# A change to a kernel

A Trainium2 kernel in raw Bass for eight cores. Each change is traced through the code before it is run; then its result is given, and at the end why.

## The inputs

From the reference program:

~~~python
D_MODEL = 1024
BATCH = 8
SEQ = 8192
DEPTH = 1
DEC_BATCH = 32
DEC_SEQ = 2048
PAST_LEN = 128
MIX_WIDTH = D_MODEL
W_A = MIX_WIDTH // 2
W_B = MIX_WIDTH - W_A
HEAD_DIM = 64
N_HEADS_A = W_A // HEAD_DIM
N_HEADS_B = W_B // HEAD_DIM
CONV_A = 3
CONV_B = 31
RMS_EPS = 1e-6
LN_EPS = 1e-5
IN_COLS = 4 * W_A + 3 * W_B
SPLITS = (W_A, 2 * W_A, 3 * W_A, 4 * W_A, 4 * W_A + W_B, 4 * W_A + 2 * W_B)
kernel_name = "hybrid_gated_conv_conformer_encoder"
def setup_inputs(seed: int = 0) -> dict:
    key = jax.random.key(seed)
    ks = jax.random.split(key, 16)
    f32 = jnp.float32
    D = D_MODEL
    x_prompt = jax.random.normal(ks[0], (BATCH, SEQ, D), f32)
    x_sample = jax.random.normal(ks[1], (DEC_BATCH, DEC_SEQ, D), f32)
    c_prompt = jax.random.normal(ks[2], (BATCH, D), f32)
    c_sample = jax.random.normal(ks[3], (DEC_BATCH, D), f32)
    norm_g = 1.0 + 0.02 * jax.random.normal(ks[4], (DEPTH, D), f32)
    w_ada = jax.random.normal(ks[5], (DEPTH, D, 3 * D), f32) * (D ** -0.5)
    b_ada = 0.02 * jax.random.normal(ks[6], (DEPTH, 3 * D), f32)
    w_in = jax.random.normal(ks[7], (DEPTH, D, IN_COLS), f32) * (D ** -0.5)
    conv_a_w = jax.random.normal(ks[8], (DEPTH, CONV_A, W_A), f32) * (CONV_A ** -0.5)
    conv_b_w = jax.random.normal(ks[9], (DEPTH, CONV_B, W_B), f32) * (CONV_B ** -0.5)
    conv_b_b = 0.02 * jax.random.normal(ks[10], (DEPTH, W_B), f32)
    ln_g = 1.0 + 0.02 * jax.random.normal(ks[11], (DEPTH, W_B), f32)
    ln_b = 0.02 * jax.random.normal(ks[12], (DEPTH, W_B), f32)
    w_out = jax.random.normal(ks[13], (DEPTH, MIX_WIDTH, D), f32) * (MIX_WIDTH ** -0.5)
    final_g = 1.0 + 0.02 * jax.random.normal(ks[14], (D,), f32)
    return {"x_prompt": x_prompt, "x_sample": x_sample, "c_prompt": c_prompt, "c_sample": c_sample,
            "norm_g": norm_g, "w_ada": w_ada, "b_ada": b_ada, "w_in": w_in,
            "conv_a_w": conv_a_w, "conv_b_w": conv_b_w, "conv_b_b": conv_b_b,
            "ln_g": ln_g, "ln_b": ln_b, "w_out": w_out, "final_g": final_g}
~~~

## The kernel

This version passes the check below. Parts that the changes do not touch are left out, as marked.

~~~python
import contextlib
import numpy as np
import concourse.bass as bass
import concourse.mybir as mybir
from concourse.bass_utils import run_bass_kernel_spmd
F32 = mybir.dt.float32
BF16 = mybir.dt.bfloat16
AF = mybir.ActivationFunctionType
ALU = mybir.AluOpType
D = 1024
NT = 512
WA_ = 512
INC = 3584
KB = 31
KA = 3
RMS_EPS = 1e-6
LN_EPS = 1e-5
N_CORES = 8
# ... lines 19 to 25 stand in the diff
        self.nc = nc
        self.stack = stack
        self.sems = {}
        self.count = {}
        self.streams = {e: [] for e in self.ENGINES}
        self.waited = {e: {} for e in self.ENGINES}
# ... lines 32 to 36 left out
        self.touch = {}
# ... lines 38 to 73 left out
    def op(self, eng, fn, reads=(), writes=(), signal=True):
        self._touch(reads, writes)
        self._need(eng, self._deps(eng, reads, writes))
        self.pending[eng].append((tuple(reads), tuple(writes)))
        if signal:
            self.count[eng] += 1
            v = self.count[eng]
            sem = self.sems[eng]
            self.streams[eng].append(lambda e, fn=fn, sem=sem: fn(e).then_inc(sem, 1))
            ev = (eng, v)
            for rs, ws in self.pending[eng]:
                for b in rs:
                    self.readers.setdefault(b, []).append(ev)
                for b in ws:
                    self.lastw[b] = ev
                    self.readers[b] = []
            self.pending[eng] = []
        else:
            self.streams[eng].append(lambda e, fn=fn: fn(e))
    def dma(self, eng, fn, reads=(), writes=(), semkey=None):
        self._touch(reads, writes)
        self._sem(semkey)
        self._need(eng, self._deps(eng, reads, writes))
        self.count[semkey] += 16
        v = self.count[semkey]
        sem = self.sems[semkey]
        self.streams[eng].append(lambda e, fn=fn, sem=sem: fn(e).then_inc(sem, 16))
        ev = (semkey, v)
        for b in reads:
            self.readers.setdefault(b, []).append(ev)
        for b in writes:
            self.lastw[b] = ev
            self.readers[b] = []
        return ev
# ... lines 108 to 117 left out
class Ring:
    def __init__(self, name, bufs, tracker):
        self.name, self.bufs, self.t = name, bufs, tracker
        self.pinned = set()
    def next(self, pin=False):
        cands = [j for j in range(len(self.bufs)) if j not in self.pinned]
        j = min(cands, key=lambda j: self.t.touch.get((self.name, j), -1 + 0.001 * j))
        self.t.clock += 1
        self.t.touch[(self.name, j)] = self.t.clock
        if pin:
            self.pinned.add(j)
        return self.bufs[j], (self.name, j)
    def unpin(self, key):
        self.pinned.discard(key[1])
def build_nc(seq_tiles=SEQ_TILES):
# ... lines 133 to 135 left out
    mac_seq, mac_first, mac_last, mac_halo = [], [], [], []
    nb = 0
    for s, n in enumerate(seq_tiles):
        for t in range(n // 2):
            mac_seq.append(s)
            mac_first.append(t == 0)
            mac_last.append(t == n // 2 - 1)
            if t == n // 2 - 1:
                mac_halo.append(None)
            else:
                mac_halo.append(nb)
                nb += 1
    HC = 16 * nb
    nc = bass.Bass("TRN2", target_bir_lowering=False)
    x_d = nc.dram_tensor("x", [ntiles * NT, D], F32, kind="ExternalInput").ap()
    cT_d = nc.dram_tensor("cT", [D, nseq], F32, kind="ExternalInput").ap()
    ng_d = nc.dram_tensor("ngT", [128, 8], F32, kind="ExternalInput").ap()
    wada_d = nc.dram_tensor("w_ada", [D, 3 * D], F32, kind="ExternalInput").ap()
    badaT_d = nc.dram_tensor("b_adaT", [128, 24], F32, kind="ExternalInput").ap()
# ... lines 155 to 161 stand in the diff
    wout_d = nc.dram_tensor("w_out", [D, D], F32, kind="ExternalInput").ap()
    fg_d = nc.dram_tensor("fg", [1, D], F32, kind="ExternalInput").ap()
    y_d = nc.dram_tensor("y", [ntiles * NT, D], F32, kind="ExternalOutput").ap()
    gate_d = nc.dram_tensor("gate_scratch", [nseq, D], F32).ap()
# ... lines 166 to 172 stand in the diff
        def sb(name, shape, dt):
            return st.enter_context(nc.sbuf_tensor(name, shape, dt))
        def ps(name, shape, dt):
            return st.enter_context(nc.psum_tensor(name, shape, dt))
# ... lines 177 to 186 stand in the diff
        ga = sb("ga", [128, 4, PH, 128], BF16)
        gb = sb("gb", [128, 4, PH, 128], BF16)
        XN = Ring("xn", [sb("xn%d" % i, [128, PH, 128], BF16) for i in range(2)], T)
        BR = Ring("br", [sb("br%d" % i, [128, PH, 128], BF16) for i in range(2)], T)
        SQ = Ring("sq", [sb("sq%d" % i, [128, NT], BF16) for i in range(2)], T)
        cbb_bc = sb("cbb_bc", [128, 512], F32)
        mask = sb("mask", [128, 16], F32)
        ident = sb("ident", [128, 128], BF16)
        mhalf = sb("mhalf", [128, 8], F32)
        cT_sb = sb("cT_sb", [128, 8, nseq], F32)
        scT = sb("scT", [128, 8, 32], F32)
        ngT = sb("ngT_sb", [128, 8], F32)
        badaT = sb("badaT_sb", [128, 24], F32)
        caT = sb("caT_sb", [128, 4 * KA], F32)
        lng = sb("lng_sb", [128, 4], F32)
        lnb = sb("lnb_sb", [128, 4], F32)
        gsT = sb("gsT", [128, 8, nseq], F32)
        shT = sb("shT", [128, 8, nseq], F32)
        fg_bc = sb("fg_bc", [128, D], F32)
        gate_bc = sb("gate_bc", [128, D], F32)
        xs = sb("xs", [128, 4, D + 2], BF16)
# ... lines 208 to 214 left out
        TPT = [sb("tp%d" % i, [128, NT + 2], F32) for i in range(5)]
        TP = Ring("tp", [t[:, 0:NT] for t in TPT], T)
        WS = Ring("ws", [sb("ws%d" % i, [128, 256], F32) for i in range(3)], T)
        PB = Ring("pb", [ps("pb%d" % i, [128, NT], F32) for i in range(8)], T)
# ... lines 219 to 224 left out
        def small_load(t, d, key):
            T.dma("sync", lambda e: e.dma_start(out=t[:], in_=d), writes=[key], semkey=("ld", key))
        small_load(cT_sb, cT_d.rearrange("(k p) s -> p k s", p=128), "cT")
        identf, ifkey = TP.next(pin=True)
# ... lines 229 to 231 left out
        for xb in XB.bufs:
            T.op("vector", lambda e, xb=xb: e.memset(xb[:, D:D + 1], float(np.sqrt(RMS_EPS * D))), writes=["xeps"])
        T.op("gpsimd", lambda e: e.memset(mhalf[:], -0.5), writes=["mhalf"])
        T.op("gpsimd", lambda e: e.memset(mask[:], 0.5), writes=["mask"])
        T.op("gpsimd", lambda e: e.affine_select(out=mask[:], in_=mask[:], compare_op=ALU.is_ge, fill=0.0,
# ... lines 237 to 247 stand in the diff
            st_, keys = win_st[n % 3]
            T.dma("sync", lambda e: e.dma_start(out=st_.rearrange("p (k c) -> p k c", k=4),
                                                in_=win_d[kh * 512:(kh + 1) * 512, blk * NT:(blk + 1) * NT].rearrange("(k p) c -> p k c", p=128)),
                  writes=keys, semkey=("wl", n % 3))
        def win_round(n, eng="gpsimd"):
            blk, kh = win_order[n]
            st_, keys = win_st[n % 3]
            T.op(eng, lambda e: e.tensor_copy(out=w_in_sb[:, 4 * kh:4 * kh + 4, blk * NT:(blk + 1) * NT], in_=st_.rearrange("p (k c) -> p k c", k=4)),
                 reads=keys, writes=[("w_in", blk, kh)])
        wo_st = {}
        def wo_load(n):
            kc, c = divmod(n, 4)
            w, wkey = wo_st[n] = WS.next(pin=True)
            T.dma("sync", lambda e: e.dma_start(out=w[:], in_=wout_d[kc * 128:(kc + 1) * 128, c * 256:(c + 1) * 256]),
                  writes=[wkey], semkey=("ws", wkey[1]))
        def wx_load(kc):
            xbuf, xkey = wo_st[kc] = XB.next(pin=True)
            T.dma("sync", lambda e: e.dma_start(out=xbuf[:, 0:D], in_=wout_d[kc * 128:(kc + 1) * 128, :]), writes=[xkey], semkey=("xl", xkey[1]))
# ... lines 266 to 279 left out
        def wg_store(s, n):
            T.dma("sync", lambda e: e.dma_start(out=wg_d[s - 1][:, n * 256:(n + 1) * 256], in_=wob[:, n % 2 * 256:n % 2 * 256 + 256]),
                  reads=[("wob", n % 2), "scT"], writes=[("wg", s, n)], semkey=("wgs", n % 2))
# ... lines 283 to 289 left out
        def wg_load(s, k):
            T.dma("sync", lambda e: e.dma_start(out=w_out_sb[:, 2 * k:2 * k + 2, :].rearrange("p k c -> p (k c)"),
                                                in_=wg_d[s - 1][:, k * 2 * D:(k + 1) * 2 * D]),
                  reads=[("wg", s, n) for n in range(8 * k, 8 * k + 8)], writes=[("w_out", kc, c) for kc in (2 * k, 2 * k + 1) for c in range(4)],
                  semkey=("wgl", k))
        a_bufs = {}
        def a_load(i, subs=range(4), after=()):
            m, q = divmod(i, 2)
            for sub in subs:
                xbuf, xkey = XB.next(pin=True)
                T.dma("sync", lambda e, xbuf=xbuf, r=4 * q + sub: e.dma_start(out=xbuf[:, 0:D], in_=x_v[m, r]),
                      reads=list(after), writes=[xkey], semkey=("xl", xkey[1]))
# ... lines 302 to 322 left out
        def xbar(i, sub):
            hT = hTb[i % 2]
            T.dma("sync", lambda e: e.dma_start_transpose(out=hT[:, :, sub * 128:(sub + 1) * 128], in_=xs[:, sub, 0:D]),
                  reads=[("xs", sub)], writes=[("hTs", i % 2, sub)], semkey=("xt", i % 2, sub))
# ... lines 327 to 345 left out
        def mod_load(kc, third, pin=False, after=()):
            xbuf, xkey = XB.next(pin=pin)
            T.dma("sync", lambda e: e.dma_start(out=xbuf[:, 0:D], in_=wada_d[kc * 128:(kc + 1) * 128, third * D:(third + 1) * D]),
                  reads=list(after), writes=[xkey], semkey=("xl", xkey[1]))
# ... lines 350 to 381 left out
        mbuf, mkey = TP.next(pin=True)
        T.op("vector", lambda e: e.tensor_copy(out=mbuf[:], in_=mbank[:]), reads=[mbkey], writes=[mkey])
        PB.unpin(mbkey)
        mt, mtkey = PB.next()
        for b in range(4):
            T.op("tensor", lambda e, b=b: e.transpose(out=mt[:, b * 128:(b + 1) * 128], in_=mbuf[:, b * 128:(b + 1) * 128], identity=identf),
                 reads=[mkey, ifkey], writes=[mtkey], signal=(b == 3))
        mt5 = mt[:].rearrange("p (b t h c) -> p t h b c", b=4, t=2, h=2)
        for third, dst, dkey in ((1, gsT, "gsT"), (0, shT, "shT")):
            bias = badaT[:, third * 8:third * 8 + 8].rearrange("p (h b) -> p h b", h=2).unsqueeze(3).to_broadcast([128, 2, 4, nseq])
            T.op("vector", lambda e, third=third, dst=dst, bias=bias: e.tensor_tensor(
                out=dst[:].rearrange("p (h b) s -> p h b s", h=2), in0=mt5[:, 1 - third, :, :, 0:nseq], in1=bias, op=ALU.add),
                reads=[mtkey, "badaT"], writes=[dkey])
            if third == 1:
                T.op("vector", lambda e: e.tensor_tensor(out=gsT[:], in0=gsT[:], in1=ngT[:].unsqueeze(2).to_broadcast([128, 8, nseq]), op=ALU.mult),
                     reads=["gsT", "ngT"], writes=["gsT"])
        TP.unpin(mkey)
        TP.unpin(ifkey)
        for kc in range(8):
# ... lines 401 to 407 stand in the diff
            win_load(n + 3)
        a_load(1)
        T.dma("sync", lambda e: e.dma_start(out=wtap, in_=wt_d), writes=gbkeys, semkey=("ld", "wtap"))
        hal = []
        Vkeys = [("t1", j, 1) for j in range(4)] + ["t1h1"]
        def hTh(k):
            return t1[:, k // 2, 1, 0:3, :].rearrange("p r n -> p (r n)")[:, 192 * (k % 2):192 * (k % 2) + HC]
        def halo_load():
            for c0 in range(0, nb, 8):
                xbuf, xkey = XB.next(pin=True)
                nrow = 16 * min(8, nb - c0)
                xn, xnkey = XN.next(pin=True)
                bs = [(m, b) for m, b in enumerate(mac_halo) if b is not None and c0 <= b < c0 + 8]
                for m, b in bs:
                    T.dma("sync", lambda e, xbuf=xbuf, b=b, c0=c0, m=m: e.dma_start(
                        out=xbuf[16 * (b - c0):16 * (b - c0) + 16, 0:D], in_=x_d[(m + 1) * MT:(m + 1) * MT + 16, :]),
                        writes=[(xkey, b)] + ([xkey] if b == c0 else []), semkey=("hl", b))
                hal.append((c0, nrow, xbuf, xkey, xn[:].rearrange("p r c -> p (r c)"), xnkey, [xkey] + [(xkey, b) for m, b in bs]))
        def halo_scale():
            for c0, nrow, xbuf, xkey, xnf, xnkey, keys in hal:
                jb, jkey = TP.next()
                c = a_square(xbuf, keys, TPT[jkey[1]][:].bitcast(BF16)[:, 0:D + 1], jkey, nrow)
                a_scale(xbuf, xkey, xnf, xnkey, c, np_=nrow)
        def halo_turn():
            for k2 in range(8):
                pb, pkey = PB.next()
                pt = pb[:].bitcast(BF16)
                for n, (c0, nrow, xbuf, xkey, xnf, xnkey, keys) in enumerate(hal):
# ... lines 436 to 438 left out
            for c0, nrow, xbuf, xkey, xnf, xnkey, keys in hal:
                XN.unpin(xnkey)
            segs = {}
            for m, b in enumerate(mac_halo):
                if b is not None:
                    lo, hi = segs.get(mac_seq[m], (16 * b, 16 * b))
                    segs[mac_seq[m]] = (min(lo, 16 * b), max(hi, 16 * b + 16))
            hkeys = [("hh", kc) for kc in range(8)]
            for mt_, op in ((gsT, ALU.mult), (shT, ALU.add)):
                for s, (lo, hi) in segs.items():
                    hv = t1[:, :, 1, 0:3, :].rearrange("p j r n -> p j (r n)").rearrange("p j (k c) -> p j k c", k=2)[:, :, :, lo:hi]
# ... lines 450 to 476 stand in the diff
            T.dma("sync", lambda e: e.dma_start(out=w[:], in_=wc_d[h]), reads=[("wcd", h)], writes=[wkey], semkey=("wcl", wkey[1]))
            wc_slot[h] = (w, [wkey], wkey)
        gate_st = {}
        def gate_load(kc, after=()):
            gate_st[kc] = mod_load(kc, 2, pin=True, after=after)
        def gate_piece(kc):
            if kc == 0:
                gate_st["bank"] = PB.next(pin=True)
                gate_st["bias"] = TP.next(pin=True)
                bb, bk = gate_st["bias"]
                for q in range(4):
                    T.dma("sync", lambda e, q=q: e.dma_start(out=bb[32 * q:32 * q + nseq, 0:256], in_=bgate_d[:, q * 256:(q + 1) * 256]),
                          writes=[(bk, q)] + ([bk] if q == 0 else []), semkey=("gb", q))
            bank, bkey = gate_st["bank"]
            xbuf, xkey = gate_st[kc]
            for q in range(4):
                T.op("tensor", lambda e, q=q: e.matmul(
                    bank[32 * q:32 * q + 32, 0:256], lhsT=scT[:, kc, :], rhs=xbuf[:, q * 256:(q + 1) * 256],
                    start=(kc == 0), stop=(kc == 7), tile_position=(0, 32 * q)),
                    reads=["scT", xkey], writes=[bkey], signal=(q == 3))
            XB.unpin(xkey)
            if kc == 7:
                bb, bk = gate_st["bias"]
                for q in range(4):
# ... lines 501 to 503 left out
                    T.dma("sync", lambda e, q=q: e.dma_start(out=gate_d[:, q * 256:(q + 1) * 256], in_=bb[32 * q:32 * q + nseq, 0:256]),
                          reads=[bk, (bk, q)], writes=[("gate_d", q)], semkey=("st_gate", q))
                TP.unpin(bk)
                PB.unpin(bkey)
        def load_gate(s):
            T.dma("sync", lambda e: e.dma_start(out=gate_bc[:], in_=gate_d[s:s + 1, :].partition_broadcast(128)),
                  reads=[("gate_d", q) for q in range(4)], writes=["gate_bc"], semkey="ld_gate")
        def mm1(i, col0, n=NT):
            bank, bkey = PB.next()
            blk = col0 // NT
            if i is None:
                for kc in range(8):
                    T.op("tensor", lambda e, bank=bank, kc=kc: e.matmul(bank[:, 0:n], lhsT=w_in_sb[:, kc, col0:col0 + 128], rhs=hTh(kc),
                                                                        start=(kc == 0), stop=(kc == 7)),
                         reads=[("w_in", blk, kc // 4), ("hh", kc)] + Vkeys, writes=[bkey], signal=(kc == 7))
                return bank, bkey
            hT = hTb[i % 2]
            for kc in range(8):
                T.op("tensor", lambda e, bank=bank, kc=kc: e.matmul(bank[:, 0:n], lhsT=w_in_sb[:, kc, col0:col0 + 128], rhs=hT[:, kc, 0:n],
                                                                    start=(kc == 0), stop=(kc == 7)),
                     reads=[("w_in", blk, kc // 4), ("hT", i % 2, kc)] + ([("hTs", i % 2, sub) for sub in range(4)] if kc == 7 else []),
                     writes=[bkey], signal=(kc == 7))
            tick()
# ... lines 527 to 535 stand in the diff
                 reads=[tkey, bkey], writes=[("t1", j, q)])
        ready = set()
        def gated_rows(grp, m, q, j):
            if m == nmac - 1 and q == 1:
                return hTb[0][:, 4 * grp + j, :], ("hT", 0, 4 * grp + j)
            return (gb if grp else ga)[:, j, 4 * q:4 * q + 4, :].rearrange("p r n -> p (r n)"), ("gb" if grp else "ga", j, q)
        def ga_mul(i, j, t, tkey, bank, bkey):
            q = i % 2
            gv, gkey = gated_rows(0, i // 2, q, j)
            T.op("vector", lambda e: e.tensor_tensor(out=gv, in0=bank[:], in1=t[:], op=ALU.mult), reads=[tkey, bkey], writes=[gkey])
# ... lines 546 to 552 stand in the diff
                ga_mul(i, j, t, tkey, bank, bkey)
        half = {}
        def pair_half(kind, i, j, h):
            ba, bb_, func, scale = KIND[kind]
            bank, bkey = mm1(i, (bb_ if h else ba) * NT + j * 128)
            if h == 0:
                t, tkey = half[kind] = TP.next(pin=True)
                act_to(t, tkey, bank, bkey, func, scale)
            else:
                t, tkey = half.pop(kind)
                second(kind, i, j, t, tkey, bank, bkey)
                TP.unpin(tkey)
        def pair(kind, i, j):
            pair_half(kind, i, j, 0)
            pair_half(kind, i, j, 1)
        def pair_all(kind, i, mid=None):
            ba, bb_, func, scale = KIND[kind]
            held = []
            for j in range(4):
                bank, bkey = mm1(i, ba * NT + j * 128)
                t, tkey = TP.next(pin=True)
# ... lines 574 to 577 left out
            for j in range(4):
                bank, bkey = mm1(i, bb_ * NT + j * 128)
                t, tkey = held[j]
                second(kind, i, j, t, tkey, bank, bkey)
                TP.unpin(tkey)
        def halo_pair(kind, j):
            ba, bb_, func, scale = KIND[kind]
            if True:
                bank, bkey = mm1(None, ba * NT + j * 128, HC)
                t, tkey = TP.next()
                act_to(t, tkey, bank, bkey, func, scale, HC)
                bank2, bkey2 = mm1(None, bb_ * NT + j * 128, HC)
                if kind == "glu":
                    uh, uhkey = halo_u
                    T.op("vector", lambda e, j=j, t=t, bank2=bank2: e.scalar_tensor_tensor(
                        out=uh[:, j * HC:(j + 1) * HC].rearrange("p (s n) -> p n s", s=PH), in0=t[:, 0:HC].rearrange("p (n s) -> p n s", s=PH),
                        scalar=1.0, in1=bank2[:, 0:HC].rearrange("p (n s) -> p n s", s=PH), op0=ALU.add, op1=ALU.mult),
                        reads=[tkey, bkey2], writes=[(uhkey, j)] + ([uhkey] if j == 0 else []))
                    T.dma("sync", lambda e, j=j: e.dma_start(out=uh_d[j * 128:(j + 1) * 128],
                                                             in_=uh[:, j * HC:(j + 1) * HC].rearrange("p (s n) -> p s n", s=PH)),
                          reads=[uhkey, (uhkey, j)], writes=[("uhd", j)], semkey=("uh", j))
                else:
                    T.op("vector", lambda e, j=j, t=t, bank2=bank2: e.tensor_tensor(
                        out=t1H[:, j, :], in0=bank2[:, 0:HC].rearrange("p (b t) -> p b t", t=16)[:, :, 0],
                        in1=t[:, 0:HC].rearrange("p (b t) -> p b t", t=16)[:, :, 0], op=ALU.mult),
# ... lines 603 to 631 stand in the diff
        def tick():
            for st_ in list(lnq):
                if st_[0]() is None:
                    st_.pop(0)
                if not st_:
                    lnq.remove(st_)
        pend = {}
        zdone = set()
        def conv(m, h):
# ... lines 641 to 652 stand in the diff
            ls, lskey = LS.next(pin=True)
            if h % 2 == 0:
                pend["xn"] = []
            xb_ = pend["xn"]
# ... lines 657 to 671 stand in the diff
                T.op("vector", lambda e: e.reduce_sum(out=ls[:, 0, :], in_=o3(), axis=mybir.AxisListType.X), reads=[ob[1]], writes=[lskey])
            def centre():
                T.op("vector", lambda e: e.scalar_tensor_tensor(out=o3(), in0=bc(0), scalar=-1.0 / 64, in1=o3(), op0=ALU.mult, op1=ALU.add),
                     reads=[ob[1], lskey], writes=[ob[1]])
            def square():
                sqb.extend(SQ.next(pin=True))
                T.op("scalar", lambda e: e.activation(out=sqb[0][:], in_=ob[0], func=AF.Square, scale=0.125), reads=[ob[1]], writes=[sqb[1]])
            def var():
                T.op("vector", lambda e: e.reduce_sum(out=ls[:, 2, :], in_=sqb[0][:].rearrange("p (r c) -> p r c", r=PH), axis=mybir.AxisListType.X),
                     reads=[sqb[1], lskey], writes=[lskey])
                SQ.unpin(sqb[1])
            def scale():
                if h % 2 == 0:
                    if spare(XN) < 1:
                        return False
                    xb_.extend(XN.next(pin=True))
                xn, xnkey = xb_
                T.op("gpsimd", lambda e: e.tensor_scalar(out=ls[:, 1, :], in0=ls[:, 2, :], scalar1=LN_EPS, scalar2=0.0, op0=ALU.add, op1=ALU.add),
# ... lines 690 to 697 left out
            if h % 2 == 1:
                got = []
                def turn():
# ... lines 701 to 705 left out
                    T.dma("sync", lambda e: e.dma_start_transpose(out=br[:], in_=xn[:].rearrange("p r c -> p (r c)")),
                          reads=[xnkey, (xnkey, 0), (xnkey, 1)], writes=[brkey], semkey=("yt", brkey[1]))
# ... lines 708 to 738 left out
        def zb(i, j):
            q = i % 2
            bank, bkey = mm1(i, 3072 + j * 128)
# ... lines 742 to 762 left out
        def conv_a(m, q, j, eng="vector"):
# ... lines 764 to 773 left out
            def tap(k):
# ... lines 775 to 788 left out
        def d_load(m, q, sub):
            xbuf, xkey = XB.next(pin=True)
            T.dma("sync", lambda e: e.dma_start(out=xbuf[:, 0:D], in_=x_v[m, 4 * q + sub]), writes=[xkey], semkey=("xl", xkey[1]))
            d_bufs[(m, q, sub)] = (xbuf, xkey)
        fin = []
        def d_group(m, q, n):
            sub, h = divmod(n, 2)
            r = 4 * q + sub
            bank, bkey = PB.next()
# ... lines 798 to 821 left out
        def d_finish():
# ... lines 823 to 828 left out
            else:
                T.op("vector", lambda e: e.scalar_tensor_tensor(out=xbuf[:, 0:D], in0=xbuf[:, 0:D], scalar=rsE[:, c:c + 1], in1=fg_bc[:],
                                                                op0=ALU.mult, op1=ALU.mult),
# ... lines 832 to 834 left out
        def y_store():
            xbuf, xkey, m, r = stq.pop(0)
            T.dma("sync", lambda e: e.dma_start(out=y_v[m, r], in_=xbuf[:, 0:D]),
                  reads=[xkey], writes=[("ydram", xkey[1])], semkey=("xst", xkey[1]))
            XB.unpin(xkey)
        def last_of_seq(m):
            return mac_last[m] and m + 1 < nmac
# ... lines 842 to 845 left out
            if 1 <= n < 5:
                xbuf, xkey, c = a_bufs[n - 1]
                a_scale(xbuf, xkey, xs[:, n - 1, 0:D], ("xs", n - 1), c)
            if 2 <= n < 6 and i > 2:
                xbar(i, n - 2)
# ... lines 851 to 856 stand in the diff
            pm = m - 1
            for f in ev.get(lo - 1, ()):
                f()
            order = list(range(lo, 36))
            if i == 1:
                order = PERIOD_1
# ... lines 863 to 883 left out
        def events(i):
            m, q = divmod(i, 2)
            pm = m - 1
            nxt = i + 1 if i + 1 < ntiles else None
            last = i == ntiles - 1
            ev = {}
# ... lines 890 to 902 stand in the diff
            if q == 1:
                cg = LAST if last else CONV if i > 1 else CONV_0
                if i > 1:
# ... lines 906 to 914 stand in the diff
                for n in range(8):
                    at(24 + n, h_mod, nxt, n)
            if pm >= 0:
                for sub in range(4):
                    if last:
                        continue
                    at((-1, -1, 9, 11)[sub], d_load, pm, q, sub)
                    at(18 + 2 * sub, d_pow)
                    at(20 + 2 * sub, d_finish)
                    at(22 + 2 * sub, y_store)
                if q == 1 and last_of_seq(pm) and not last:
                    for k in range(4):
                        at(25 + 2 * k, wg_load, mac_seq[m], k)
                if q == 0:
                    for j in range(4):
                        at(2 * j, conv_a, pm, 0, j)
                        at(25 + 2 * j, conv_a, pm, 1, j)
            if last:
                for j in range(4):
                    at(32 + j, conv_a, m, 0, j)
# ... lines 935 to 957 left out
        turn_tile(1)
        for j in range(4):
            pair("glu", 1, j)
            u_store(1, j)
            if j < 3:
# ... lines 963 to 975 stand in the diff
            for j in range(4):
                halo_pair("glu", j)
        if nb:
            halo_back()
        for n in range(3, 6):
            gate_load(n)
        T.dma("sync", lambda e: e.dma_start(out=cbb_bc[:], in_=cbb_d.partition_broadcast(128)), writes=["cbb"], semkey="ld_cbb")
        T.dma("sync", lambda e: e.dma_start(out=fg_bc[:], in_=fg_d.partition_broadcast(128)), writes=["fg_bc"], semkey="ld_fg")
        if nb:
# ... lines 985 to 997 stand in the diff
        P = PERIOD_1
        for h, p, eng in ((5, 3, "vector"), (6, 4, "vector"), (7, 6, "vector")):
            at(P[p], wc_build, h, eng)
        at(P[8], lambda: TP.unpin(wt2[1]))
        for h, p in enumerate((0, 1, 2, 6, 7, 10, 11, 12)):
            at(P[p], wc_store, h)
        if ntiles > 2:
            for sub in range(4):
                at(P[sub], a_load, 2, (sub,))
            for n in range(5):
                at(P[(2, 3, 4, 5, 7)[n]], a_next, 2, n)
            for sub in range(4):
                at(P[8], xbar, 2, 3 - sub)
            for n in range(8):
                at(P[12 + n], h_mod, 2, n)
        for n in range(2, 8):
            at(P[n - 2], gate_piece, n)
        at(P[11], t1_rows1, 0)
        at(P[11], t1_rows0, 0)
        at(P[7], load_gate, 0)
# ... lines 1018 to 1069 left out
def _core_inputs(k, x_prompt, x_sample, c_prompt, c_sample, shared):
    xs4 = x_sample[4 * k:4 * k + 4].reshape(-1, D)
    x = np.concatenate([x_prompt[k], xs4], axis=0)
    cT = np.ascontiguousarray(np.concatenate([c_prompt[k][None], c_sample[4 * k:4 * k + 4]], axis=0).T)
    m = {"x": np.ascontiguousarray(x, dtype=np.float32), "cT": cT.astype(np.float32)}
# ... lines 1075 to 1089 stand in the diff
        "ngT": f(np.asarray(norm_g)[0].reshape(8, 128).T),
        "w_ada": f(np.asarray(w_ada)[0]),
        "b_adaT": f(np.asarray(b_ada)[0].reshape(24, 128).T),
        "b_gate": f(np.asarray(b_ada)[0][2 * D:].reshape(1, D).repeat(5, axis=0)),
        "w_in": f(np.asarray(w_in)[0]),
        "caT": f(np.asarray(conv_a_w)[0].reshape(KA, 4, 128).transpose(2, 1, 0).reshape(128, 4 * KA)),
        "wtap": _wtap(np.asarray(conv_b_w, dtype=np.float32)[0]),
        "cbb": f(np.asarray(conv_b_b)[0].reshape(1, 512)),
        "lngT": f(np.asarray(ln_g)[0].reshape(4, 128).T),
        "lnbT": f(np.asarray(ln_b)[0].reshape(4, 128).T),
        "w_out": f(np.asarray(w_out)[0]),
        "fg": f(np.asarray(final_g).reshape(1, D)),
    }
def kernel(x_prompt, x_sample, c_prompt, c_sample, norm_g, w_ada, b_ada, w_in,
           conv_a_w, conv_b_w, conv_b_b, ln_g, ln_b, w_out, final_g):
    x_prompt = np.asarray(x_prompt, dtype=np.float32)
    x_sample = np.asarray(x_sample, dtype=np.float32)
    c_prompt = np.asarray(c_prompt, dtype=np.float32)
    c_sample = np.asarray(c_sample, dtype=np.float32)
# ... lines 1109 to 1119 left out
~~~

## The check

Each version is built for the chip and then run in the instruction-level simulator with its race detector on. The run must end, and the outputs must be finite and agree with the reference within bounds. A version can fail by a data race, a semaphore race, a deadlock, NaN or inf, wrong values, a read of memory that it has not written, or a refusal by the build. The simulator fills memory that was never written with NaN and refuses most reads of bytes that still belong to an earlier tile.

## Change 1, to the kernel above

~~~diff
--- before.py
+++ after.py
@@ -19,7 +19,9 @@
 SEQ_TILES = (16, 4, 4, 4, 4)
 PH = 8
 MT = 1024
-SH = 5
+SH = 3
+NTP = 8 * SH * PH
+NWC = 8 * NTP
 class Tracker:
     ENGINES = ("tensor", "vector", "scalar", "gpsimd", "sync")
     def __init__(self, nc, stack):
@@ -155,7 +157,7 @@
     bgate_d = nc.dram_tensor("b_gate", [nseq, D], F32, kind="ExternalInput").ap()
     win_d = nc.dram_tensor("w_in", [D, INC], F32, kind="ExternalInput").ap()
     ca_d = nc.dram_tensor("caT", [128, 4 * KA], F32, kind="ExternalInput").ap()
-    wt_d = nc.dram_tensor("wtap", [128, 32 * SH * PH], F32, kind="ExternalInput").ap()
+    wt_d = nc.dram_tensor("wtap", [128, 8 * NTP], F32, kind="ExternalInput").ap()
     cbb_d = nc.dram_tensor("cbb", [1, 512], F32, kind="ExternalInput").ap()
     lng_d = nc.dram_tensor("lngT", [128, 4], F32, kind="ExternalInput").ap()
     lnb_d = nc.dram_tensor("lnbT", [128, 4], F32, kind="ExternalInput").ap()
@@ -166,7 +168,7 @@
     u_d = nc.dram_tensor("u_scratch", [2, 512, PH, 128], BF16).ap()
     uh_d = nc.dram_tensor("uh_scratch", [512, PH, 2 * max(nb, 1)], BF16).ap()
     wg_d = nc.dram_tensor("wg_scratch", [max(nseq - 1, 1), 128, 8 * D], BF16).ap()
-    wc_d = nc.dram_tensor("wc_scratch", [8, 128, 4 * SH * 128], BF16).ap()
+    wc_d = nc.dram_tensor("wc_scratch", [8, 128, NWC], BF16).ap()
     x_v = x_d.rearrange("(m n r) d -> m r n d", n=128, r=PH)
     y_v = y_d.rearrange("(m n r) d -> m r n d", n=128, r=PH)
     with contextlib.ExitStack() as st:
@@ -177,10 +179,11 @@
         T = Tracker(nc, st)
         w_in_sb = sb("w_in_sb", [128, 8, INC], BF16)
         w_out_sb = sb("w_out_sb", [128, 8, D], BF16)
-        WC = Ring("wc", [sb("wc%d" % i, [128, 4 * SH * 128], BF16) for i in range(2)], T)
-        V = sb("V", [128, 32, 132], BF16)
-        VH = sb("VH", [128, 32, 2 * max(nb, 1)], BF16)
-        u_sb = sb("u_sb", [128, 4, NT], BF16)
+        WC = Ring("wc", [sb("wc%d" % i, [128, NWC], BF16) for i in range(2)], T)
+        V = sb("V", [128, 48, 132], BF16)
+        VL = sb("VL", [128, 64, 2], BF16)
+        VH = sb("VH", [128, 64, 2 * max(nb, 1)], BF16)
+        u_sb = sb("u_sb", [128, 2, NT], BF16)
         t1 = sb("t1", [128, 4, 2, 6, 128], BF16)
         t1L = sb("t1L", [128, 4, 1], BF16)
         t1H = sb("t1H", [128, 4, max(nb, 1)], BF16)
@@ -237,11 +240,12 @@
                                                  base=0, pattern=[[-8, 16]], channel_multiplier=1), reads=["mask"], writes=["mask"])
         T.op("gpsimd", lambda e: e.affine_select(out=mask[:], in_=mask[:], compare_op=ALU.is_ge, fill=0.0,
                                                  base=7, pattern=[[8, 16]], channel_multiplier=-1), reads=["mask"], writes=["mask"])
+        T.op("vector", lambda e: e.tensor_tensor(out=mask[:, 0:8], in0=mask[:, 0:8], in1=mask[:, 8:16], op=ALU.add), reads=["mask"], writes=["mask"])
         T.op("vector", lambda e: e.memset(scT[:], 0.0), writes=["scT"])
         T.op("scalar", lambda e: e.activation(out=scT[:, :, 0:nseq], in_=cT_sb[:], func=AF.Silu), reads=["cT", "scT"], writes=["scT"])
         win_order = [(blk, kh) for blk in (5, 4, 0, 2, 3, 1, 6) for kh in range(2)]
         win_st = [(ga[:].rearrange("p j r n -> p (j r n)").bitcast(F32), [("ga", j, q) for j in range(4) for q in range(2)]),
-                  (V[:].rearrange("p g c -> p (g c)")[:, 0:4096].bitcast(F32), [("V", j) for j in range(4)] + ["Vl", "Vr"]),
+                  (V[:].rearrange("p g c -> p (g c)")[:, 0:4096].bitcast(F32), [(k, n) + hf for n in range(3) for k, hf in (("V", (0,)), ("V", (1,)), ("Vl", ()), ("Vr", ()))]),
                   (w_out_sb[:].rearrange("p k c -> p (k c)")[:, 0:4096].bitcast(F32), [("w_out", kc, c) for kc in range(4) for c in range(4)])]
         def win_load(n):
             blk, kh = win_order[n]
@@ -401,7 +405,7 @@
             T.op("vector", lambda e, kc=kc: e.tensor_scalar(out=hTb[0][:, kc, :], in0=hTb[0][:, kc, :], scalar1=gsT[:, kc, 0:1],
                                                             scalar2=shT[:, kc, 0:1], op0=ALU.mult, op1=ALU.add),
                  reads=[("hT", 0, kc), "gsT", "shT"], writes=[("hT", 0, kc)])
-        wtap = gb[:].rearrange("p j r n -> p (j r n)").bitcast(F32)[:, 0:32 * SH * PH]
+        wtap = gb[:].rearrange("p j r n -> p (j r n)").bitcast(F32)[:, 0:8 * NTP]
         gbkeys = [("gb", j, q) for j in range(4) for q in range(2)]
         for n in range(5):
             win_round(n)
@@ -450,27 +454,27 @@
                     T.op("gpsimd", lambda e, mt_=mt_, op=op, s=s, lo=lo, hi=hi, hv=hv: e.tensor_tensor(
                         out=hv, in0=hv, in1=mt_[:, :, s:s + 1].rearrange("p (j k) s -> p j k s", j=4).to_broadcast([128, 4, 2, hi - lo]), op=op),
                         reads=hkeys + ["gsT", "shT"], writes=hkeys + Vkeys)
-        NWC = 4 * SH * 128
         wc_stage = [(w[:], [("wc", n)]) for n, w in enumerate(WC.bufs)]
         wflat = w_out_sb[:].rearrange("p k c -> p (k c)")
-        for n in (2, 0, 1):
+        for n in (3, 4, 2, 0, 1):
             wc_stage.append((wflat[:, n * NWC:(n + 1) * NWC], [("w_out", kc, c) for kc in range(8) for c in range(4)
                                                               if n * NWC < kc * D + c * 256 + 256 and kc * D + c * 256 < (n + 1) * NWC]))
         wc_slot = {}
         wt2 = []
         def taps_keep():
-            wt2.extend(TP.next(pin=True))
-            T.op("vector", lambda e: e.tensor_copy(out=wt2[0][:, 0:480], in_=wtap[:, 800:1280]), reads=gbkeys, writes=[wt2[1]])
+            t, tkey = TP.next(pin=True)
+            wt2.extend((TPT[tkey[1]][:].bitcast(BF16), tkey))
+            T.op("vector", lambda e: e.tensor_copy(out=wt2[0][:, 0:4 * NTP], in_=wtap[:, 4 * NTP:8 * NTP]), reads=gbkeys, writes=[wt2[1]])
         def taps(h):
-            return wtap[:, h * 160:(h + 1) * 160] if h < 5 else wt2[0][:, (h - 5) * 160:(h - 4) * 160]
+            return wtap[:, h * NTP:(h + 1) * NTP] if h < 4 else wt2[0][:, (h - 4) * NTP:(h - 3) * NTP]
         def wc_build(h, eng):
-            w, keys = wc_stage[h] if h < 5 else wc_stage[h - 5]
+            w, keys = wc_stage[h % 7]
             T.op(eng, lambda e: e.tensor_tensor(
-                out=w.rearrange("p (a c) -> p a c", c=16), in0=taps(h).unsqueeze(2).to_broadcast([128, 160, 16]),
-                in1=mask[:].unsqueeze(1).to_broadcast([128, 160, 16]), op=ALU.mult), reads=(gbkeys if h < 5 else [wt2[1]]) + ["mask"], writes=keys)
+                out=w.rearrange("p (a c) -> p a c", c=8), in0=taps(h).unsqueeze(2).to_broadcast([128, NTP, 8]),
+                in1=mask[:, 0:8].unsqueeze(1).to_broadcast([128, NTP, 8]), op=ALU.mult), reads=(gbkeys if h < 4 else [wt2[1]]) + ["mask"], writes=keys)
             wc_slot[h] = (w, keys, None)
         def wc_store(h):
-            w, keys = wc_stage[h] if h < 5 else wc_stage[h - 5]
+            w, keys = wc_stage[h % 7]
             T.dma("sync", lambda e: e.dma_start(out=wc_d[h], in_=w), reads=keys, writes=[("wcd", h)], semkey=("wcs", h))
         def wc_load(h):
             w, wkey = WC.next(pin=True)
@@ -527,9 +531,14 @@
             return bank, bkey
         def act_to(t, tkey, bank, bkey, func, scale=1.0, n=NT):
             T.op("scalar", lambda e: e.activation(out=t[:, 0:n], in_=bank[:, 0:n], func=func, scale=scale), reads=[bkey], writes=[tkey])
-        def u_mul(j, t, tkey, bank, bkey):
-            T.op("vector", lambda e: e.scalar_tensor_tensor(out=u_sb[:, j, :], in0=t[:], scalar=1.0, in1=bank[:], op0=ALU.add, op1=ALU.mult),
-                 reads=[tkey, bkey], writes=[("u", j)])
+        def u_buf(i, j):
+            if i < 2 and j >= 2:
+                return SQ.bufs[j - 2][:], ("sq", j - 2)
+            return u_sb[:, j % 2, :], ("u", j % 2)
+        def u_mul(i, j, t, tkey, bank, bkey):
+            u, ukey = u_buf(i, j)
+            T.op("vector", lambda e: e.scalar_tensor_tensor(out=u, in0=t[:], scalar=1.0, in1=bank[:], op0=ALU.add, op1=ALU.mult),
+                 reads=[tkey, bkey], writes=[ukey])
         def t1_mul(i, j, t, tkey, bank, bkey):
             q = i % 2
             T.op("vector", lambda e: e.tensor_tensor(out=t1[:, j, q, 1:5, :].rearrange("p r n -> p (r n)"), in0=bank[:], in1=t[:], op=ALU.mult),
@@ -546,7 +555,7 @@
         KIND = {"glu": (5, 4, AF.Tanh, 0.5), "a1": (0, 2, AF.Copy, 1.0), "a2": (3, 1, AF.Silu, 1.0)}
         def second(kind, i, j, t, tkey, bank, bkey):
             if kind == "glu":
-                u_mul(j, t, tkey, bank, bkey)
+                u_mul(i, j, t, tkey, bank, bkey)
             elif kind == "a1":
                 t1_mul(i, j, t, tkey, bank, bkey)
             else:
@@ -603,29 +612,48 @@
                         reads=[tkey, bkey2], writes=["t1H"])
         def halo_back():
             for j in range(4):
-                T.dma("sync", lambda e, j=j: e.dma_start(out=VH[:, 8 * j:8 * j + 8, :],
-                                                         in_=uh_d[j * 128:(j + 1) * 128].rearrange("(g c) s n -> (c s) g n", c=16)),
+                T.dma("sync", lambda e, j=j: e.dma_start(out=VH[0:64, 16 * j:16 * j + 16, :],
+                                                         in_=uh_d[j * 128:(j + 1) * 128].rearrange("(g c) s n -> (c s) g n", c=8)),
                       reads=[("uhd", j)], writes=[("VH", j)], semkey=("vh", j))
+        def halo_copy():
+            T.dma("sync", lambda e: e.dma_start(out=VH[64:128], in_=VH[0:64]), reads=[("VH", j) for j in range(4)], writes=["VH1"], semkey="vh1")
         def u_store(i, j):
             m, q = divmod(i, 2)
+            u, ukey = u_buf(i, j)
             T.dma("sync", lambda e: e.dma_start(out=u_d[m % 2, j * 128:(j + 1) * 128, 4 * q:4 * q + 4, :],
-                                                in_=u_sb[:, j, :].rearrange("p (s n) -> p s n", s=4)),
-                  reads=[("u", j)], writes=[("ud", m % 2, q, j)], semkey=("us", q, j))
-        def v_left(m):
+                                                in_=u.rearrange("p (s n) -> p s n", s=4)),
+                  reads=[ukey], writes=[("ud", m % 2, q, j)], semkey=("us", q, j))
+        def vs(m, j):
+            n = (4 * m + j) % 3
+            return n, V[:, 16 * n:16 * n + 16, :]
+        def v_left(m, j):
+            n, v = vs(m, j)
             if mac_first[m]:
-                T.op("gpsimd", lambda e: e.memset(V[:, :, 0:2], 0.0), writes=["Vl"])
+                T.op("gpsimd", lambda e: e.memset(v[:, :, 0:2], 0.0), writes=[("Vl", n)])
             else:
-                T.op("gpsimd", lambda e: e.tensor_copy(out=V[:, :, 0:2], in_=V[:, :, 128:130]), reads=[("V", j) for j in range(4)], writes=["Vl"])
-        def v_right(m):
+                T.op("gpsimd", lambda e: e.tensor_copy(out=v[:, :, 0:2], in_=VL[:, 16 * j:16 * j + 16, :]), reads=[("VL", j)], writes=[("Vl", n)])
+        def v_right(m, j):
+            n, v = vs(m, j)
             b = mac_halo[m]
-            if b is None:
-                T.op("gpsimd", lambda e: e.memset(V[:, :, 130:132], 0.0), writes=["Vr"])
-            else:
-                T.op("gpsimd", lambda e: e.tensor_copy(out=V[:, :, 130:132], in_=VH[:, :, 2 * b:2 * b + 2]), reads=[("VH", j) for j in range(4)], writes=["Vr"])
+            for hf in range(2):
+                p, c = slice(64 * hf, 64 * hf + 64), slice(130 - hf, 132 - hf)
+                if b is None:
+                    T.op("vector", lambda e, p=p, c=c: e.memset(v[p, :, c], 0.0), reads=[("V", n, hf)], writes=[("Vr", n)])
+                else:
+                    T.op("vector", lambda e, p=p, c=c: e.tensor_copy(out=v[p, :, c], in_=VH[p, 16 * j:16 * j + 16, 2 * b:2 * b + 2]),
+                         reads=["VH1" if hf else ("VH", j), ("V", n, hf)], writes=[("Vr", n)])
         def v_load(m, j):
-            T.dma("sync", lambda e: e.dma_start(out=V[:, 8 * j:8 * j + 8, 2:130],
-                                                in_=u_d[m % 2, j * 128:(j + 1) * 128].rearrange("(g c) s n -> (c s) g n", c=16)),
-                  reads=[("ud", m % 2, 0, j), ("ud", m % 2, 1, j)], writes=[("V", j)], semkey=("vl", j))
+            n, v = vs(m, j)
+            for hf in range(2):
+                T.dma("sync", lambda e, hf=hf: e.dma_start(out=v[64 * hf:64 * hf + 64, :, 2 - hf:130 - hf],
+                                                           in_=u_d[m % 2, j * 128:(j + 1) * 128].rearrange("(g c) s n -> (c s) g n", c=8)),
+                      reads=[("ud", m % 2, 0, j), ("ud", m % 2, 1, j), ("Vl", n)], writes=[("V", n, hf)],
+                      semkey=("vl", n, hf))
+        def v_keep(m, j):
+            if not mac_last[m]:
+                n, v = vs(m, j)
+                T.op("gpsimd", lambda e: e.tensor_copy(out=VL[:, 16 * j:16 * j + 16, :], in_=v[:, :, 128:130]),
+                     reads=[("V", n, 0), ("V", n, 1), ("Vr", n)], writes=[("VL", j)])
         lnq = []
         def spare(ring):
             return len(ring.bufs) - len(ring.pinned)
@@ -641,12 +669,13 @@
             j = h // 2
             bank, bkey = PB.next(pin=True)
             w, wkeys, wkey = wc_slot.pop(h)
-            for g in range(4):
-                for k in range(SH):
-                    T.op("tensor", lambda e, g=g, k=k: e.matmul(
-                        bank[:, g * 128:(g + 1) * 128], lhsT=V[:, 4 * h + g, k:k + 128], rhs=w[:, (g * SH + k) * 128:(g * SH + k + 1) * 128],
+            n, v = vs(m, j)
+            for g in range(8):
+                for k, off in enumerate((0, 2, 3)):
+                    T.op("tensor", lambda e, g=g, k=k, off=off: e.matmul(
+                        bank[:, g * 64:(g + 1) * 64], lhsT=v[:, 8 * (h % 2) + g, off:off + 128], rhs=w[:, (g * SH + k) * 64:(g * SH + k + 1) * 64],
                         start=(k == 0), stop=(k == SH - 1)),
-                        reads=wkeys + [("V", j), "Vl", "Vr"], writes=[bkey], signal=(g == 3 and k == SH - 1))
+                        reads=wkeys + [("V", n, 0), ("V", n, 1), ("Vl", n), ("Vr", n)], writes=[bkey], signal=(g == 7 and k == SH - 1))
             if wkey is not None:
                 WC.unpin(wkey)
             ob = []
@@ -657,15 +686,15 @@
             sqb = []
             def o3():
                 return ob[0].rearrange("p (r c) -> p r c", r=PH)
-            cb = cbb_bc[:, h * 64:(h + 1) * 64].rearrange("p (g c) -> p g c", g=4).unsqueeze(1).to_broadcast([128, PH, 4, 16])
+            cb = cbb_bc[:, h * 64:(h + 1) * 64].rearrange("p (g c) -> p g c", g=8).unsqueeze(1).to_broadcast([128, PH, 8, 8])
             def bc(k):
                 return ls[:, k, :].unsqueeze(2).to_broadcast([128, PH, 64])
             def evac():
                 if spare(TP) < 2:
                     return False
                 ob.extend(TP.next(pin=True))
-                o4 = ob[0].rearrange("p (r g c) -> p r g c", r=PH, g=4)
-                T.op("vector", lambda e: e.tensor_tensor(out=o4, in0=bank[:].rearrange("p (g r c) -> p r g c", g=4, r=PH), in1=cb, op=ALU.add),
+                o4 = ob[0].rearrange("p (r g c) -> p r g c", r=PH, g=8)
+                T.op("vector", lambda e: e.tensor_tensor(out=o4, in0=bank[:].rearrange("p (g r c) -> p r g c", g=8, r=PH), in1=cb, op=ALU.add),
                      reads=[bkey, "cbb"], writes=[ob[1]])
                 PB.unpin(bkey)
             def mean():
@@ -851,6 +880,7 @@
         CONV = (14, 17, 20, 23, 25, 27, 29, 31)
         PERIOD_1 = list(range(40, 44)) + list(range(8, 16)) + list(range(24, 36))
         CONV_0 = tuple(PERIOD_1[p] for p in (0, 1, 3, 5, 7, 9, 11, 14))
+        P1_BEFORE = [7] + [PERIOD_1[p] for p in (2, 6, 10)]
         LAST = (9, 11, 13, 15, 33, 35, 25, 26)
         def period(i, ev, lo=0):
             m, q = divmod(i, 2)
@@ -890,13 +920,13 @@
             def at(g, f, *a):
                 ev.setdefault(g, []).append(lambda: f(*a))
             if q == 1 and i > 1:
-                at(-1, v_left, m)
-                at(-1, v_right, m)
+                for j in range(3):
+                    at(-1, v_left, m, j)
                 at(-1, t1_rows1, m)
             for j in range(4):
                 if i > 1:
                     at(2 * j + 1, u_store, i, j)
-                    if q == 1:
+                    if q == 1 and j < 3:
                         at(2 * j + 5, v_load, m, j)
             if q == 1 and i > 1:
                 at(15, t1_rows0, m)
@@ -906,9 +936,16 @@
                     at(5, wc_load, 0)
                     at(5, wc_load, 1)
                 for n, g in enumerate(cg):
+                    if n % 2 == 0:
+                        at(g - 1 if i > 1 else P1_BEFORE[n // 2], v_right, m, n // 2)
                     at(g, conv, m, n)
+                    if n % 2 == 0:
+                        at(g, v_keep, m, n // 2)
                     if n + 2 < 8 and i > 1:
                         at(g, wc_load, n + 2)
+                    if n == 1:
+                        at(g, v_left, m, 3)
+                        at(g, v_load, m, 3)
             if nxt is not None and i > 1:
                 for n in range(6):
                     at(1 + 2 * n, a_next, nxt, n)
@@ -963,13 +1000,14 @@
                 wc_build(j, "vector")
         if nb:
             halo_turn()
-        for j in range(4):
-            v_load(0, j)
+        for j in range(3):
+            v_left(0, j)
+        for n in range(3):
+            gate_load(n)
+        v_load(0, 0)
         taps_keep()
         wc_build(3, "vector")
         wc_build(4, "vector")
-        for n in range(3):
-            gate_load(n)
         for j in range(3):
             pair("a2", 0, j)
         if nb:
@@ -985,13 +1023,15 @@
             for j in range(4):
                 halo_pair("a1", j)
         gate_piece(0)
+        if nb:
+            halo_copy()
         gate_load(6)
+        v_load(0, 1)
         BR.unpin(halo_u[1])
-        v_left(0)
-        v_right(0)
         pair("a2", 0, 3)
         gate_piece(1)
         gate_load(7)
+        v_load(0, 2)
         ev = events(1)
         def at(g, f, *a):
             ev.setdefault(g, []).insert(0, lambda: f(*a))
@@ -1075,15 +1115,16 @@
     m.update(shared)
     return m
 def _wtap(w):
-    out = np.zeros((16, PH, 32, SH, PH), np.float32)
-    wg = w.reshape(KB, 32, 16)
-    for s in range(PH):
-        for m in range(SH):
-            for r in range(PH):
-                tap = PH * (m - 2) + s - r + 15
-                if 0 <= tap < KB:
-                    out[:, s, :, m, r] = wg[tap].T
-    return np.ascontiguousarray(out.reshape(128, 32 * SH * PH))
+    out = np.zeros((2, 8, PH, 64, SH, PH), np.float32)
+    wg = w.reshape(KB, 64, 8)
+    for hf, shifts in enumerate(((0, 2, None), (1, 3, 4))):
+        for m, k in enumerate(shifts):
+            for s in range(PH):
+                for r in range(PH):
+                    tap = -1 if k is None else PH * (k - 2) + s - r + 15
+                    if 0 <= tap < KB:
+                        out[hf, :, s, :, m, r] = wg[tap].T
+    return np.ascontiguousarray(out.reshape(128, 8 * NTP))
 def _shared(norm_g, w_ada, b_ada, w_in, conv_a_w, conv_b_w, conv_b_b, ln_g, ln_b, w_out, final_g):
     f = lambda a: np.ascontiguousarray(np.asarray(a, dtype=np.float32))
     return {
~~~

### Trace

1. Hunks in order.
- Constants: SH=3, NTP=192, NWC=1536.
- wt_d becomes [128,1536]; wc_d becomes [8,128,1536].
- SBUF: WC 2×1536, V [128,48,132], new VL, VH [128,64,·], u_sb two slots.
- New vector add folding mask[:,8:16] into mask[:,0:8].
- win_st[1] keys renamed to ("V",n,hf), ("Vl",n), ("Vr",n).
- wtap view widens to 1536 fp32 of gb.
- wc_stage has 7 entries; taps_keep copies to bf16; wc_build uses c=8 and h%7.
- u_buf borrows SQ for i<2, j>=2.
- halo_back, halo_copy, vs, v_left, v_right, v_load, v_keep are rewritten over three V slots.
- conv runs 8 groups × 3 matmuls, offsets (0,2,3); evac uses g=8.
- Events and prologue are rescheduled; _wtap gets a new layout.

2. Space per partition. WC: 10240→6144 bytes (−4096). V: 8448→12672 (+4224). VL +256. nb = 7+1+1+1+1 = 11, so VH: 1408→2816 (+1408). u_sb: 4096→2048 (−2048). The net is −256 bytes. gb holds 2048 fp32, enough for 1536. TPT as bf16 holds 1028 columns, enough for 768.

3. Mask. The selects keep 0.5 where 8c ≤ p ≤ 8c+7. After the add, column c<8 is set for p//8=c or p//8=c+8. Partition p = hf·64+c·8+s matches `out[hf, :, s, ...]` and the "(c s)" load layout. The add reads and writes "mask", so it is ordered against the gpsimd selects. Both inputs start at partition 0.

4. Convolution indices. Half 0 holds block n at column n+2; half 1 holds it at column n+1.
- off=0: half 0 gives block t−2 (k=0), half 1 gives t−1 (k=1).
- off=2: blocks t (k=2) and t+1 (k=3).
- off=3: half 0 has zero taps, half 1 gives t+2 (k=4).
This agrees with `((0, 2, None), (1, 3, 4))`. The largest column read is 130. Half 0 has 0:2 from v_left, 2:130 from the load, 130:132 from v_right. Half 1 has column 0 from v_left, 1:129 loaded, 129:131 from v_right. Every column read is written, so zero taps never meet NaN.

5. v_keep reads 128:130. Half 0 gives blocks 126, 127, correct for the next left edge. Half 1 gives block 127 and the right halo; only the first survives, because v_load overwrites column 1. v_load reads ("Vl",n), so that overwrite follows v_left. v_keep reads ("Vr",n), which orders column 129. Partition start 64 with 64 partitions is used on both operands of the vector copy.

6. PSUM. Each group of 64 columns runs its three matmuls before the next start=True. A later start clears bits only of finished groups, and the Trainium skill, "PSUM — Partial Sum Buffer", says data survives the clear. Column order (r c) matches evac's "(g r c)".

7. Slot rotation, n=(4m+j)%3. m=0: 0,1,2,0. m=1: 1,2,0,1. Last, m=15: 0,1,2,0. Slot j=3 reuses slot j=0. At cg[1] the order on this slot is conv(m,1), v_left(m,3), v_load(m,3), after v_keep(m,0) at cg[0].
- v_left(m,3) overwrites 0:2 under ("Vl",n), which both convs read: ordered.
- v_load(m,3) writes ("V",n,hf), read by the convs and v_keep: ordered. Half 0 writes 2:130, and the earlier v_right half 0 wrote 130:132: disjoint. Half 1 writes 1:129 against 129:131: disjoint.
- v_right(m,3) writes ("Vr",n) after its readers.
- The next macro's v_left at −1 on these slots waits on conv readers of ("Vl",n). Column 1 of half 1 was written by an older load, which those convs waited for.
VL j is written by v_keep(m,j) and read by v_left(m+1,j) under ("VL",j); mac_first and mac_last pair up.

8. v_right timing. CONV: groups 13, 22, 24, 28 (for cg 14, 20→19, corrected: cg[0,2,4,6] = 14, 20, 25, 29, giving 13, 19, 24, 28). v_load j=0..2 sit at 5, 7, 9 and j=3 at 17: all earlier. LAST: cg[0,2,4,6] = 9, 13, 33, 25 gives 8, 12, 32, 24; loads at 5, 7, 9, 11 precede them. conv 4 runs at 33 with slot 2 untouched. For i=1: P1_BEFORE = 7, 42, 10, 14 against convs at 40, 43, 11, 15, and v_load(0,3) at 41. Key 7 is not in PERIOD_1; it fires only through `ev.get(lo - 1, ())` with lo=8. The call for period 1 is left out; the range starting at 8 and the chosen value fit lo=8.

9. Semaphores. ("vl",n,hf) is reused only after a write-after-write wait on ("V",n,hf). "vh1" is used once. halo_copy reads all four ("VH",j); it comes after halo_back in the prologue order. VH[0:64] is fully written: 4×16 groups × 22 columns. v_right half 1 reads "VH1". The halo_back transfer has 16×22 elements per partition over 64 partitions, with 44-byte runs.

10. win_st[1] covers bf16 columns 0:4096, slots 0 and 1 (2112 each). The order has 14 entries; n%3=1 includes 13. v_left(0,j) writes ("Vl",n) and so waits for any earlier win_round. Would a late win_load of n=10 or 13 land in V after v_left and v_load(0,0)? The old code issued v_load(0,0..3) at this same point, needing the staging finished, and the schedule of those loads is left out; v_left now stands there, ahead of v_load(0,0), with no win call between. The keys cover all names.

11. wc_stage. Entries 2..6 are n=3,4,2,0,1 of w_out_sb, the top ending at 7680 ≤ 8192. h=7 takes stage 0 = WC buf 0, built at P[6]=10 with insert(0), after conv 0, which read it. wc_store(0) at P[0] precedes it. wc_store(7) at P[12], conv 7 at P[14]. h=5, 6 take n=0, 1 at P[3], P[4], stored at 10, 11. Neighbouring 1536 boundaries are multiples of 256, so the keys are disjoint. w_out staging (0:4096 for win n=11) shares keys kc 0..3. h=2 and 3 lie above 4608.

12. taps. h=4 now reads wt2, and taps_keep precedes wc_build(4). h=3 reads wtap 576:768 under gbkeys. The bf16 rounding of taps times 0.5 is exact into a bf16 output. wt2 is unpinned at P[8], after build 7.

13. u buffers. For i<2, j=2,3 use SQ under ("sq",j−2), the ring's own keys, so square() waits for u_store's reads. The first conv comes after. For i=0, u j=0,1 are overwritten by glu(1) only after u_store(0,j) if that was issued earlier; those lines are left out. For i>1, u_store at 2j+1 must be issued before u_mul j+2; with pairs on groups (2j, 2j+1), u_store(j) fires at 2j+1, well before 2j+5. The body of period is left out, and v_load at 2j+5 follows it either way.

14. Weighing. The index arithmetic agrees with the reference, every column read is written, space shrinks, and each reuse carries a key. The riskiest access is v_load half 1 overwriting column 1 after v_left, closed by `("Vl", n)` in its reads; next is v_right(0,0) at key 7, which depends on lo=8. No printed line shows a fault, so the forecast is a pass, with a data race as the most likely residual failure.

Verdict before the run: it passes the check (chance of passing: 66 in 100).

### Result

The version passed the check.

## Why change 1 passed

A near version failed with a data race:

~~~text
RaceCondition: Single-core race (core 0)
WRITE(V) without proper synchronization with prior op WRITE(V) that updates sm58 to 16, but this WRITE only waited on sm58 >= 0. The prior op is SDMA packets on HWDGE queue of SP (qSPDynamicHW) engines 0,1,2,3,4,5,6,7,8,9,10,11,12,13,14,15 (#89 on engine 0).
The two writes touch different bytes of one aligned 4-byte SBUF block, which the hardware read-modify-writes as a unit.
[cut]
~~~

From that version to this one:

~~~diff
--- before.py
+++ after.py
@@ -639,8 +639,8 @@
                 p, c = slice(64 * hf, 64 * hf + 64), slice(130 - hf, 132 - hf)
                 if b is None:
-                    T.op("vector", lambda e, p=p, c=c: e.memset(v[p, :, c], 0.0), writes=[("Vr", n)])
+                    T.op("vector", lambda e, p=p, c=c: e.memset(v[p, :, c], 0.0), reads=[("V", n, hf)], writes=[("Vr", n)])
                 else:
                     T.op("vector", lambda e, p=p, c=c: e.tensor_copy(out=v[p, :, c], in_=VH[p, 16 * j:16 * j + 16, 2 * b:2 * b + 2]),
-                         reads=["VH1" if hf else ("VH", j)], writes=[("Vr", n)])
+                         reads=["VH1" if hf else ("VH", j), ("V", n, hf)], writes=[("Vr", n)])
         def v_load(m, j):
             n, v = vs(m, j)
@@ -881,4 +881,5 @@
         PERIOD_1 = list(range(40, 44)) + list(range(8, 16)) + list(range(24, 36))
         CONV_0 = tuple(PERIOD_1[p] for p in (0, 1, 3, 5, 7, 9, 11, 14))
+        P1_BEFORE = [7] + [PERIOD_1[p] for p in (2, 6, 10)]
         LAST = (9, 11, 13, 15, 33, 35, 25, 26)
         def period(i, ev, lo=0):
@@ -922,5 +923,4 @@
                 for j in range(3):
                     at(-1, v_left, m, j)
-                    at(-1, v_right, m, j)
                 at(-1, t1_rows1, m)
             for j in range(4):
@@ -937,4 +937,6 @@
                     at(5, wc_load, 1)
                 for n, g in enumerate(cg):
+                    if n % 2 == 0:
+                        at(g - 1 if i > 1 else P1_BEFORE[n // 2], v_right, m, n // 2)
                     at(g, conv, m, n)
                     if n % 2 == 0:
@@ -944,5 +946,4 @@
                     if n == 1:
                         at(g, v_left, m, 3)
-                        at(g, v_right, m, 3)
                         at(g, v_load, m, 3)
             if nxt is not None and i > 1:
@@ -1028,6 +1029,4 @@
         v_load(0, 1)
         BR.unpin(halo_u[1])
-        for j in range(3):
-            v_right(0, j)
         pair("a2", 0, 3)
         gate_piece(1)
~~~

The weakest place is the right edge of half 1 of a V slot. `v_load` writes `2 - hf:130 - hf` and `v_right` writes `slice(130 - hf, 132 - hf)`. A row is 132 bf16, or 264 bytes.

For hf=1, column 128 (bytes 256–257, DMA) and column 129 (bytes 258–259, vector) share one aligned 4-byte block. For hf=0, and in the old kernel's `2:130` against `130:132`, the boundary falls at byte 260, so no ordering was needed.

The near version's `v_right` had no key in common with `v_load`. Its message reports a WRITE(V) that waited only on sm58 >= 0 against an SP DMA raising sm58 to 16. In the printed code, only a half-1 `v_load` and a half-1 `v_right` write different bytes of one such block of V. The value 16 is the first use of that `("vl", n, 1)` semaphore, so the load belongs to m=0. Adding `("V", n, hf)` to the reads of both `v_right` branches makes the vector write wait for that load. The repair also moves each `v_right` call behind the `v_load` of its own block; in the near version some calls, such as those at -1, came before it. `("Vl", n)` in the reads of `v_load` covers columns 0 and 1.

The Trainium skill, "SBUF — State Buffer", reports that DMAs into SBUF write exactly the intended bytes at 2-byte offsets. The chip case is not run.

The trace in hindsight. The trace missed the boundary that mattered. Step 7 says "1:129 against 129:131: disjoint". The elements are disjoint, but columns 128 and 129 share bytes 256–259. Those writes are ordered by `("V", n, hf)` in the reads of `v_right`, which no step quotes. Step 14 therefore ranked the left edge as riskiest, and named `v_right(0,0)` only for its place at key 7.

Steps 4, 5 and 7 carried the forecast through the index arithmetic and slot rotation. The net −256 bytes of step 2 and the corrected groups 13, 19, 24, 28 of step 8 recount correctly.

Steps 8 (lo=8), 10 (win loads) and 13 (`u_store` order) rested on left-out lines. The pass settles them for the simulator.

To carry over. When a change shifts a bf16 SBUF region by an odd number of columns, test neighbouring writes, one from an engine and one from a DMA, for overlap in aligned 4-byte blocks, not in elements. Then find the key that orders the two writes.
